# A change to a kernel

A Trainium2 kernel in raw Bass. Each change is traced through the code before it is run; then its result is given, and at the end why.

## The inputs

From the reference program:

~~~python
D_MODEL = 1024
BATCH = 1
SEQ = 256
DEPTH = 2
D_MLSTM = D_MODEL
N_MLSTM_HEADS = 4
MLSTM_HEAD_DIM = D_MLSTM // N_MLSTM_HEADS
D_CONV = D_MODEL
N_CONV_GROUPS = 8
D_MIX = D_MLSTM + D_CONV
D_IN_PROJ = 2 * D_MLSTM + 2 * D_CONV
MLSTM_CONV_K = 4
CONFORMER_CONV_K = 31
CHUNK = 128
D_FF = 4 * D_MODEL
N_ADA = 6
EPS = 1e-6
DEPTH_2 = 1
MEM_LEN = 256
RMS_EPS = 1e-6
NEG_INF = -1e30
FORCE = 1e6
POOL_WINDOWS = (2, 4, 8, 16)
POOL_GROUPS = len(POOL_WINDOWS)
POOL_GROUP_DIM = D_MODEL // 8
POOL_WIDTH = POOL_GROUPS * POOL_GROUP_DIM
NSA_HEADS = 16
NSA_KV_HEADS = 4
NSA_GROUP = NSA_HEADS // NSA_KV_HEADS
HEAD_DIM = 64
NSA_WIDTH = NSA_HEADS * HEAD_DIM
KV_WIDTH = NSA_KV_HEADS * HEAD_DIM
CMP_LEN = 32
CMP_STRIDE = 16
SEL_BLOCK = 64
N_SELECT = 16
WINDOW = 512
NSA_Q_BLOCK = 64
X_HEADS = 4
X_HEAD_DIM = 128
X_WIDTH = X_HEADS * X_HEAD_DIM
N_BUCKETS = 32
MAX_DISTANCE = 128
PEER_HEADS = 8
N_KEYS = 128
N_EXPERTS = N_KEYS * N_KEYS
PEER_QDIM = 256
PEER_HALF = PEER_QDIM // 2
def setup_inputs(seed=0):
    out = dict(first_inputs(seed))
    for name, value in second_inputs(seed + 1).items():
        if name != "x":
            out[name + "_2"] = value
    return out
def setup_inputs(seed=0):
    import zlib
    import numpy as np
    out = dict(_drawn_inputs(seed))
    spreads = {}
    factors = {'b_conv_m': 5.224,
     'g_mh': 3.716,
     'b_dw': 3.966,
     'g_cn': 2.967,
     'b_cn': 8.0,
     'pe_k_2': 64.0,
     'g_mem_2': 8.0,
     'g_ffn_2': 5.874,
     'rel_bias_2': 3.061,
     'pool_scale_2': 3.895}
    for name, (base, spread) in spreads.items():
        noise = np.random.default_rng([zlib.crc32(name.encode()), seed]).standard_normal(out[name].shape)
        drawn = base * np.exp(spread * noise) if base else spread * noise
        out[name] = __import__('jax').numpy.asarray(drawn.astype(out[name].dtype))
    for name, factor in factors.items():
        out[name] = (out[name] * factor).astype(out[name].dtype)
    return out
~~~

## The kernel

This version passes the check below. Parts that the changes do not touch are left out, as marked.

~~~python
from contextlib import ExitStack
import concourse.bass as bass
import numpy as np
from concourse import mybir
ALU = mybir.AluOpType
ACT = mybir.ActivationFunctionType
AX = mybir.AxisListType
F32 = mybir.dt.float32
U32 = mybir.dt.uint32
P = 128
T = 256
D = 1024
CT = D // P
DEPTH = 2
# ... lines 15 to 21 left out
SLOT = 2048
RING = 4
ADA_TILES = 48
ADA_FIRST = 16
# ... lines 26 to 29 left out
B_ADA, G_PRE_MIX, G_PRE_MLP, G_POST_MIX, G_POST_MLP = 0, 48, 56, 64, 72
# ... lines 31 to 33 left out
NH, G, R, HD = 16, 4, 4, 64
N_BUCKETS = 32
CMP_LEN, CMP_STRIDE = 32, 16
NCMP = (T - CMP_LEN) // CMP_STRIDE + 1
# ... lines 38 to 40 left out
PH, TOPK = 8, 16
NBUF = 12
NDIAG = 8
BATCH = 2
LAG = 2
SLOTS = 2 * PH * TOPK
SINGLES = SLOTS - 8
# ... lines 48 to 58 stand in the diff
FILL = [["pool0", "pool1"], ["gm0", "gm1"], ["gm2", "gm3"], ["gm4", "gm5"], ["gm6", "gm7"], ["gm8", "gm9"],
        ["mix", "gm10", "gm11"], ["pool_out0", "pool_out1"], ["nsa_out0", "nsa_out1"], ["nsa_out2", "nsa_out3"]]
def weight_jobs():
    jobs = []
    for l in range(DEPTH):
# ... lines 64 to 73 left out
        for j in range(16):
            jobs.append(("w_ff2", l, j))
        jobs.append(("memv1", 2, 1) if l else ("memk1", 2, 0))
    for j in ("kcmp", "vcmp", "q0", "q1", "q2", "q3", "ksel", "vsel", "kwin", "vwin", "qx0", "qx1"):
# ... lines 78 to 84 stand in the diff
    if name in ("w_in", "w_ff1"):
        return a[name][l][:, 256 * j:256 * j + 256]
    if name == "w_out":
        return a[name][l][:, P * j:P * j + P]
    if name == "w_ff2":
        return a[name][l][2048 * (j % 2):2048 * (j % 2) + 2048, P * (j // 2):P * (j // 2) + P]
    if name in ("q0", "q1", "q2", "q3"):
        starts = [512 + 256 * int(name[1]) + HD * (r + 2 * hf) for r in range(2) for hf in range(2)]
        return np.concatenate([a["w_in_2"][0][:, c:c + HD] for c in starts], axis=1)
    parts = ("kcmp", "vcmp", "ksel", "vsel", "kwin", "vwin")
    if name in parts:
        c = KV0 + 256 * parts.index(name)
        return a["w_in_2"][0][:, c:c + 256]
    base = name.rstrip("0123456789")
    j = int(name[len(base):])
    if base in ("pool", "qx", "gm"):
        c = {"pool": 0, "qx": QX0, "gm": GM0}[base] + 256 * j
        return a["w_in_2"][0][:, c:c + 256]
    if base in ("memk", "memv"):
        c = 512 * (base == "memv") + 256 * j
        return a["w_mem_kv_2"][0][:, c:c + 256]
    if base in ("pool_out", "x_out"):
        return a[f"w_{base}_2"][0][:, 512 * j:512 * j + 512]
    w = {"nsa_out": "w_nsa_out_2", "peer_q": "w_peer_q_2"}[base]
    return a[w][0][:, 256 * j:256 * j + 256]
def by_partition(w):
    k, n = w.shape
    return w.reshape(k // P, P, n).transpose(1, 0, 2).reshape(P, k // P * n)
def lay_out(a):
# ... lines 114 to 131 left out
    for m, w in enumerate(cmp):
        for lo in (0, HD):
            out["wcmp"][m, lo:lo + HD, :, lo:lo + HD] = w
# ... lines 135 to 140 stand in the diff
    for n in ("c", "b_gates", "mem_2", "rel_bias_2", "g_ffn_2", "g_final_2"):
        out[n] = a[n]
# ... lines 143 to 160 left out
def build_program(nc, a, out):
    ctx = ExitStack()
    with ctx:
        def sb(name, shape, dt=F32):
            return ctx.enter_context(nc.sbuf_tensor(name, shape, dt))
# ... lines 166 to 169 left out
        region = sb("region", [P, 32768])
        at = 0
# ... lines 172 to 183 left out
        def piece(lo, n):
            return region[:, lo:lo + n]
        gm = piece(0, 6144).rearrange("p (c t) -> p c t", t=T)
# ... lines 187 to 190 left out
        merged = piece(10240, 2048).rearrange("p (c t) -> p c t", t=T)
        q2T = piece(12288, 2048).rearrange("p (c t) -> p c t", t=T)
        cmpT = piece(14336, 1024).rearrange("p (m c t) -> p m c t", m=2, t=T)
        oxT = piece(14336, 1024).rearrange("p (c t) -> p c t", t=T)
# ... lines 195 to 210 left out
        s_sb = piece(0, 4096).rearrange("p (b c t) -> p b c t", b=PH, t=P)
        h_tok = piece(8192, 2048).rearrange("p (s d) -> p s d", s=2)
        x_tok = xT[:, :, :].rearrange("p c t -> p (c t)").rearrange("p (s d) -> p s d", s=2)
# ... lines 214 to 222 stand in the diff
        row_square = tmp[:, 2:4, :].rearrange("p c t -> p (c t)")
        aside = sb("aside", [P, SLOT + D])
        memT = aside[:, 0:SLOT].rearrange("p (c t) -> p c t", t=T)
# ... lines 226 to 232 left out
        def small_piece(lo, n, rows=P):
            return small[0:rows, lo:lo + n]
        first = sb("first", [P, 2080])
# ... lines 236 to 292 left out
        half = small_piece(256, 64).bitcast(U32).rearrange("p (c k) -> p c k", c=2)
        half_f = small_piece(320, 64).rearrange("p (c k) -> p c k", c=2)
        part = small_piece(384, 64).rearrange("p (c k) -> p c k", c=2)
        ids = small_piece(448, 256).bitcast(U32)
        half_ids = small_piece(1472, 4).bitcast(U32)
        gate = small_piece(704, 256).rearrange("p (u k) -> p u k", k=TOPK)
        gsum = sb("gsum", [P, 2 * PH])
        v_mean = gsum[:, 8:16]
        dots = small_piece(960, 256).rearrange("p (u k) -> p u k", k=TOPK)
        wgt = small_piece(1216, 256).rearrange("p (u k) -> p u k", k=TOPK)
        query_late = [aside[:, 0:SLOT], first[:, 0:SLOT], small_piece(1536, SLOT)]
        iota16 = sb("iota16", [P, TOPK])
        bias_dram = nc.dram_tensor("bias_dram", (P, NH, 512), F32, kind="Internal").ap()
        pj = [ctx.enter_context(nc.psum_tensor(f"pj{i}", [P, 2, T], F32)) for i in range(2)]
# ... lines 307 to 309 left out
        def sem(name):
            if name not in sems:
                sems[name] = ctx.enter_context(nc.semaphore(name))
            return sems[name]
        ring_full = [sem(f"ring_full{i}") for i in range(RING)]
        jobs = weight_jobs()
        job_at = {j: n for n, j in enumerate(jobs)}
# ... lines 317 to 320 left out
        MERGE_BANKS, GATE_BANK, banks = [], None, 60 * DEPTH + 1
# ... lines 322 to 324 left out
        GATE_BANK = banks
        banks += 1
        for (g, s), names in zip(UNITS, FILL):
            for k, name in enumerate(names):
# ... lines 329 to 331 left out
                elif name[:7] == "nsa_out":
                    MERGE_BANKS.append(banks % 2)
                    banks += 1
                else:
                    banks += 2 if name == "mix" else 1
# ... lines 337 to 343 stand in the diff
            sp.dma_start(c_act, a["c"].partition_broadcast(P)).then_inc(sem("c_in"), 16)
            n = 0
# ... lines 346 to 371 left out
            for n, (name, l, j) in enumerate(jobs):
                if n >= RING:
                    sp.wait_ge(sem("slot_used"), n - RING + 1)
# ... lines 375 to 377 left out
                elif name == "gm0":
                    sp.dma_start(query_late[0], a["query_late"][0]).then_inc(sem("late_in"), 16)
# ... lines 380 to 386 stand in the diff
            sp.wait_ge(sem("scores_kept"), len(UNITS))
            sp.dma_start(g_fin, a["g_final_2"].partition_broadcast(P)).then_inc(sem("late_in"), 16)
            sp.wait_ge(sem("u_used"), SLOTS)
            for n, (s, lo, hi) in enumerate(((0, 0, D), (1, 0, 512), (1, 512, D))):
                sp.wait_ge(sem("out_ready"), n + 1)
                sp.dma_start(out[0, P * s:P * s + P, lo:hi], h_tok[:, s, lo:hi]).then_inc(sem("out_done"), 16)
            sp.wait_ge(sem("out_done"), 48)
        @block.gpsimd
        def _(pool):
# ... lines 396 to 446 left out
            for s in range(2):
                n = P * (s + 1)
                src = bass.AP(tensor=bias_dram.tensor, offset=255 - P * s, ap=[[NH * 512 - 1, P], [512, NH], [1, n]])
                pool.dma_start(bias[s], src).then_inc(sem("toeplitz_in"), 16)
# ... lines 451 to 458 left out
            for j in range(3):
# ... lines 460 to 465 stand in the diff
                if n == 0 or n == 8:
# ... lines 467 to 474 stand in the diff
                    pool.wait_ge(sem("sums_open"), 2)
                if n >= NBUF:
                    pool.wait_ge(sem("v_used"), n - NBUF + 1)
                if n >= SLOTS - 2:
                    break
                nc.gpsimd.indirect_dma_start(
                    out=uv[n % NBUF], out_offset=None, in_=a["peer_uv"],
                    in_offset=bass.IndirectOffsetOnAxis(ap=ids[:, n:n + 1], axis=0)).then_inc(sem(f"uv_row{n % NBUF}"), 16)
            halves = a["peer_uv"].rearrange("n (h d) -> (n h) d", h=2)
            pool.wait_ge(sem("ids_ready"), 2 * PH + 2)
            for hf in range(2):
                for n in range(SLOTS - 2, SLOTS):
                    pool.wait_ge(sem("v_used"), n - NBUF + (3 if hf else 1))
                    i = 2 * hf + n % 2
                    nc.gpsimd.indirect_dma_start(
                        out=uv[n % NBUF][:, D * hf:D * hf + D], out_offset=None, in_=halves,
                        in_offset=bass.IndirectOffsetOnAxis(ap=half_ids[:, i:i + 1], axis=0)).then_inc(sem(f"uv_row{n % NBUF + 2 * hf}"), 16)
        @block.tensor
        def _(pe):
            bank = 0
            emptied = {"proj_drained": 0, "merge_drained": 0}
            emptied_at = []
            def take_bank(by="proj_drained", other=False):
                nonlocal bank
                if bank >= 2 and not other:
                    pe.wait_ge(sem(emptied_at[bank - 2][0]), emptied_at[bank - 2][1])
                emptied[by] += 1
                emptied_at.append((by, emptied[by]))
                bank += 1
                return pj[(bank - 1) % 2]
# ... lines 505 to 524 left out
            def norm_pair(n):
                name, half = (("memk0", 1), ("memk1", 0), ("memv1", 0), ("memv1", 1))[n]
# ... lines 527 to 546 left out
                    i.then_inc(sem("slot_used"), 1)
# ... lines 548 to 567 left out
                    i.then_inc(sem("slot_used"), 1)
            def wide(name, l, js, first_wait=None):
                if first_wait is not None:
                    banks = [take_bank(), take_bank()]
# ... lines 572 to 578 left out
                                i.then_inc(sem("slot_used"), 1)
# ... lines 580 to 584 left out
            def wide_first(js):
                banks = [take_bank(), take_bank()]
# ... lines 587 to 591 left out
                        i.then_inc(sem("slot_used"), 1)
# ... lines 593 to 599 left out
            for l in range(DEPTH):
# ... lines 601 to 752 left out
                        i.then_inc(sem("slot_used"), 1)
# ... lines 754 to 769 left out
                for c in range(CT):
                    at = 2 * (c % 4) + c // 4
# ... lines 772 to 798 left out
                    i.then_inc(sem("slot_used"), 1)
# ... lines 800 to 802 left out
            def columns(name, src, by="proj_drained", k_tiles=CT, tiles=(0, 1), last=True):
                w = second_slot(name).rearrange("p (k n) -> p k n", k=k_tiles)
                b = take_bank(by)
                for n, m in enumerate(tiles):
                    for k in range(k_tiles):
                        i = nc.tensor.matmul(b[:, n, :], w[:, k, P * m:P * m + P], src[:, k, :], start=(k == 0), stop=(k == k_tiles - 1))
                if last:
                    i.then_inc(sem("slot_used"), 1)
                else:
                    i.then_inc(sem("half_slot"), 1)
# ... lines 813 to 818 left out
                i.then_inc(sem("slot_used"), 1)
# ... lines 820 to 826 left out
                        i.then_inc(sem("slot_used"), 1)
# ... lines 828 to 833 left out
                i.then_inc(sem("slot_used"), 1)
# ... lines 835 to 847 left out
            for m in range(2):
                for k in range(CT):
                    i = nc.tensor.matmul(pair[0][:, m, :], w[:, k, P * m:P * m + P], hT[:, k, :], start=(k == 0), stop=(k == CT - 1))
                    if m and k == CT - 1:
                        i.then_inc(sem("slot_used"), 1)
                    i = nc.tensor.matmul(pair[1][:, 0, 48 * m:48 * m + 48], hT[:, k, P * m:P * m + P], wgn[:, k, :], start=(k == 0), stop=(k == CT - 1))
                if m == 0:
                    pe.wait_ge(sem("cmp_kept"), 1)
                    for n in range(2):
                        lo, hi = 32 * n, 32 * n + 2 * NCMP
# ... lines 858 to 860 left out
            def scores(u):
# ... lines 862 to 864 left out
                if g == "x":
                    for h in range(XH):
                        i = nc.tensor.matmul(st[:, h, :], qxT[:, h, P * s:P * s + P], kxT[:, h, :], start=True, stop=True)
                    i.then_inc(sem("scores2_made"), 1)
# ... lines 869 to 875 left out
                compressed(0).then_inc(sem("scores2_made"), 1)
# ... lines 877 to 881 left out
                pe.wait_ge(sem("scores2_made"), 2 * u + 1)
                compressed(HD).then_inc(sem("scores2_made"), 1)
# ... lines 884 to 886 left out
            columns("qx1", hT)
            pe.wait_ge(sem("cmp_kept"), 2)
            for g in range(2):
# ... lines 890 to 900 stand in the diff
                spare = ms[1].rearrange("p a t -> p (a t)")
                pe.wait_ge(sem("probs_ready"), u + 1)
# ... lines 903 to 935 left out
            def fill(name):
# ... lines 937 to 944 left out
                elif name[:8] == "pool_out":
                    pe.wait_ge(sem("mix_kept"), 1)
                    columns(name, poolT, by="merge_drained", k_tiles=4, last=False)
                    columns(name, poolT, by="merge_drained", k_tiles=4, tiles=(2, 3))
                elif name[:7] == "nsa_out":
                    pe.wait_ge(sem("o_kept"), 2 * G)
                    columns(name, oT, by="merge_drained")
                else:
                    columns(name, hT)
            for u in range(len(UNITS)):
                if u + 1 < len(UNITS):
                    scores(u + 1)
                fill(FILL[u][0])
# ... lines 958 to 982 stand in the diff
                for hf in range(2):
                    i = nc.tensor.matmul(acc[:, s, 512 * hf:512 * hf + 512], ident[:, :], x_tok[:, s, 512 * hf:512 * hf + 512], start=True, stop=False)
                i.then_inc(sem("sums_open"), 1)
            def to_channels(s):
                for hf in range(2):
                    pe.wait_ge(sem("tok_ready"), 3 * s + hf + 1)
                    b = take_bank().rearrange("p a t -> p (a t)")
                    for c in range(4):
# ... lines 991 to 997 stand in the diff
                    pe.wait_ge(sem("sub_scores_kept"), h)
                for s in tiles:
# ... lines 1000 to 1012 left out
            def peer_query(j, part):
                nonlocal query_bank
                late = j - (PH - 3)
                if late < 0:
                    w = second_slot(f"peer_q{j}").rearrange("p (k n) -> p k n", k=CT)
                else:
                    pe.wait_ge(sem("late_in"), 64)
                    w = query_late[late].rearrange("p (k n) -> p k n", k=CT)
                if part == 0:
                    query_bank = take_bank()
                m, k0 = part // 2, 4 * (part % 2)
                for k in range(k0, k0 + 4):
                    i = nc.tensor.matmul(query_bank[:, m, :], w[:, k, P * m:P * m + P], hT[:, k, :], start=(k == 0), stop=(k == CT - 1))
# ... lines 1026 to 1039 stand in the diff
            open_sums(1)
            pe.wait_ge(sem("sub_scores_kept"), 1)
            sub_scores(0, (1,))
# ... lines 1043 to 1051 stand in the diff
                    pe.wait_ge(sem(f"uv_row{m % NBUF + 2}"), 16 * (m // NBUF + 1))
                for hf in range(2):
                    i = nc.tensor.matmul(acc[:, u % 2, 512 * hf:512 * hf + 512], diag[:, m % NDIAG, :], uv[m % NBUF][:, D + 512 * hf:D + 512 * hf + 512],
# ... lines 1055 to 1059 left out
        def _(act):
            steps = 0
            def link(i):
                nonlocal steps
                steps += 1
                i.then_inc(sem("act_step"), 1)
                act.wait_ge(sem("act_step"), steps)
# ... lines 1067 to 1070 left out
            def std_x():
# ... lines 1072 to 1074 left out
                nc.scalar.activation(x_inv, x_pos, ACT.Sqrt, bias=eps_col[:, 0:1], scale=1.0 / D).then_inc(sem("x_std"), 1)
            def norm_pair(n):
                act.wait_ge(sem("sums_kept"), n + 1)
                nc.scalar.activation(y_inv, y_sum, ACT.Sqrt, bias=eps_col[:, 0:1], scale=1.0 / D).then_inc(sem("y_std"), 1)
# ... lines 1079 to 1096 left out
                    act.wait_ge(sem("slot_used"), job_at[job] + 1)
# ... lines 1098 to 1111 left out
            def drain_y(l, which, c, job, other=None):
                nonlocal bank
                n = 2 * l + which - 2
                act.wait_ge(sem("slot_used"), job_at[job] + 1)
                src = (other or pj[bank % 2])[:, 0, :]
# ... lines 1117 to 1126 left out
            def keep_mem(name, half, src):
                act.wait_ge(sem("slot_used"), job_at[(name, 2, half)] + 1)
                j = int(name[4:])
                dst = kxT[:, 2 * j + half, :] if name[:4] == "memk" else vx[:, half, 256 * j:256 * j + 256]
# ... lines 1131 to 1230 left out
                    act.wait_ge(sem("slot_used"), job_at[("w_ff1", l, j)] + 1)
# ... lines 1232 to 1241 left out
            def drain2(dst, name, func=ACT.Copy, shape=None):
                nonlocal bank
                act.wait_ge(sem("slot_used"), job_at[(name, 2, 0)] + 1)
                src = pj[bank_of()][:, :, :]
                if shape:
                    src = src.rearrange("p a t -> p (a t)")
                bank += 1
                return nc.scalar.activation(dst, src, func).then_inc(sem("proj_drained"), 1)
            merged_banks = 0
# ... lines 1251 to 1254 left out
                act.wait_ge(sem("slot_used"), job_at[(name, 2, 0)] + 1)
# ... lines 1256 to 1332 left out
            for u, (g, s) in enumerate(UNITS):
# ... lines 1334 to 1336 left out
                if g != "x":
                    turned += 1
                    act.wait_ge(sem("turned"), turned)
                    nc.scalar.copy(pcmpT[0:nb, :, :].rearrange("p r t -> p (r t)"), spare[0:nb, :]).then_inc(sem("spare_kept"), 1)
                for m in range(1 if g == "x" else 2):
                    for j in range(2 if g == "x" else s + 1):
                        turned += 1
                        act.wait_ge(sem("turned"), turned)
                        dst = probsT[:, m, j].rearrange("p r t -> p (r t)")
                        if g == "x" and j == 0:
                            nc.scalar.copy(dst, spare).then_inc(sem("spare_kept"), 1)
                            continue
                        nc.scalar.copy(dst, pj[bank_of()][:, :, :].rearrange("p a t -> p (a t)")).then_inc(sem("proj_drained"), 1)
# ... lines 1350 to 1361 left out
                else:
                    i = nc.scalar.copy(oT[:, 2 * g:2 * g + 2, P * s:P * s + P], o[:, 0, :].rearrange("p (a t) -> p a t", a=2))
                i.then_inc(sem("proj_drained"), 1)
# ... lines 1365 to 1371 stand in the diff
                nonlocal bank
                act.wait_ge(sem("slot_used"), job_at[("peer_q1", 2, 0)] + j)
                nc.scalar.copy(qpT[:, 2 * j:2 * j + 2, :], pj[bank_of()][:, :, :]).then_inc(sem("qp_kept"), 1)
# ... lines 1375 to 1377 left out
            def keep_scores(j):
                act.wait_ge(sem("sub_scores"), j + 2)
                nc.scalar.copy(s_sb[:, j].rearrange("p c t -> p (c t)"), ms[j % 2][:, :, :].rearrange("p a t -> p (a t)")).then_inc(sem("sub_scores_kept"), 1)
# ... lines 1381 to 1385 left out
            def weigh(g):
                first, size = GROUPS[g]
                u, k = divmod(first, TOPK)
                act.wait_ge(sem("u_used"), first + size)
                nc.scalar.activation(wgt[:, u, k:k + size], dots[:, u, k:k + size], ACT.Gelu, scale=row_inv[:, u % 2:u % 2 + 1]).then_inc(sem("gelu_done"), 1)
            def diagonals(g):
                first, size = GROUPS[g]
                act.wait_ge(sem("wgt_ready"), g + 1)
                for m in range(first, first + size):
                    u, k = divmod(m, TOPK)
# ... lines 1396 to 1403 stand in the diff
                    act.wait_ge(sem("tok_turned"), 2 * s + hf + 1)
                    nc.scalar.copy(hT[:, 4 * hf:4 * hf + 4, P * s:P * s + P], pj[bank_of()][:, :, :].rearrange("p a t -> p (a t)").rearrange("p (c t) -> p c t", t=P)).then_inc(sem("hp_ready"), 1)
# ... lines 1406 to 1409 left out
                link(nc.scalar.activation(row_square, acc[:, s, 0:512], ACT.Square, accum_out=mstat[:, 0, s:s + 1]))
                link(nc.scalar.activation(mstat[:, 1, s:s + 1], mstat[:, 1, s:s + 1], ACT.Identity, bias=eps_col[:, 0:1], scale=1.0 / D))
# ... lines 1412 to 1426 stand in the diff
                act.wait_ge(sem("v_used"), (2 * PH - 1 + s) * TOPK)
                link(nc.scalar.activation(h_tok[:, s, :], acc[:, s, :], ACT.Square, accum_out=mstat[:, 0, s:s + 1]))
                nc.scalar.activation(mstat[:, 1, s:s + 1], mstat[:, 0, s:s + 1], ACT.Sqrt, bias=eps_col[:, 0:1], scale=1.0 / D).then_inc(sem("row_std"), 1)
            for u in range(2 * PH):
                if u:
                    gate_exp(u)
# ... lines 1433 to 1443 stand in the diff
                    if u == 2 * PH - 1 and (first + size) % TOPK == 6:
                        final_std(0)
            nc.scalar.activation(gsum[:, 0:1], eps_col[:, :], ACT.Sqrt)
# ... lines 1447 to 1452 left out
            nc.scalar.activation(mstat[:, 1, 1:2], mstat[:, 0, 1:2], ACT.Sqrt, bias=mstat[:, 1, 0:1], scale=1.0 / D).then_inc(sem("row_std"), 1)
        @block.vector
        def _(dve):
            steps = 0
            invs = 0
            def count(i):
                nonlocal steps
                steps += 1
                i.then_inc(sem("dve_step"), 1)
                return steps
            def link(i):
                dve.wait_ge(sem("dve_step"), count(i))
# ... lines 1465 to 1502 left out
                        dve.wait_ge(sem("dve_step"), made)
# ... lines 1504 to 1524 left out
                    dve.wait_ge(sem("dve_step"), scaled[c])
# ... lines 1526 to 1530 left out
            last = {}
# ... lines 1532 to 1537 left out
                        dve.wait_ge(sem("dve_step"), last[c])
# ... lines 1539 to 1559 left out
            def ada_tile(w, at=None):
                nonlocal ada_at
                at = ada_at if at is None else at
# ... lines 1563 to 1573 left out
            def ada_chunks(count_):
                first = (ada_at - ADA_FIRST) // 2
# ... lines 1576 to 1582 left out
            def modulation(l, first, last_col, kinds):
                dve.wait_ge(sem("ada_used"), ADA_TILES * l + last_col)
                link(nc.vector.tensor_tensor(modc[:, l, first:last_col], mod_sum[:, ADA_TILES * l + first:ADA_TILES * l + last_col], pc[:, l, B_ADA + first:B_ADA + last_col], ALU.add))
                for n in kinds:
                    src, g, one = ((8, G_PRE_MIX, 1.0), (32, G_PRE_MLP, 1.0), (16, G_POST_MIX, 0.0), (40, G_POST_MLP, 0.0))[n]
# ... lines 1588 to 1652 left out
                    dve.wait_ge(sem("dve_step"), scaled[b])
# ... lines 1654 to 1691 left out
            for m in range(2):
                for g in range(2):
                    for hf in range(2):
                        src = cmpT[:, m, g, 16 * hf:16 * hf + 16 * NCMP].rearrange("p (c i) -> p c i", i=16)
# ... lines 1696 to 1713 left out
            def merge(job, tiles, branch, how):
                nonlocal merge_jobs
                sm, v, b = job
                dve.wait_ge(sem(sm), v)
                src = pj[b][:, :, :]
                g = gm[:, CT * branch + tiles:CT * branch + tiles + 2, :]
                dst = merged[:, tiles:tiles + 2, :]
                if how == "first":
                    i = nc.vector.tensor_tensor(dst, src, g, ALU.mult)
                    return i.then_inc(sem("merge_drained"), 1)
                link(nc.vector.tensor_tensor(g, src, g, ALU.mult))
                nc.vector.tensor_tensor(dst, dst, g, ALU.add).then_inc(sem("merge_drained"), 1)
# ... lines 1726 to 1729 left out
                dve.wait_ge(sem("scores2_made"), min(2 * u + 2, 2 * G + u + 1))
# ... lines 1731 to 1768 left out
            def pool_windows():
# ... lines 1770 to 1772 left out
                src = poolT
                for k in range(4):
                    sh, dst = 1 << k, win[k % 2]
                    nc.vector.tensor_copy(dst[:, k:4, 0:sh], src[:, k:4, 0:sh])
                    link(nc.vector.tensor_tensor(dst[:, k:4, sh:T], src[:, k:4, sh:T], src[:, k:4, 0:T - sh], ALU.add))
                    src = dst
# ... lines 1779 to 1793 left out
            for u in range(len(UNITS)):
# ... lines 1795 to 1797 left out
                    scaled_scores(u + 1)
                if u == 1:
# ... lines 1800 to 1814 stand in the diff
                    lo = 512 * hf
                    nc.vector.tensor_tensor(h_tok[:, s, lo:lo + 512], acc[:, s, lo:lo + 512], g_ffn[:, lo:lo + 512], ALU.mult).then_inc(sem("tok_ready"), 1)
            def invert_row(s):
                dve.wait_ge(sem("row_std"), 2 * s + 2)
                nc.vector.reciprocal(row_inv[:, s:s + 1], mstat[:, 1, s:s + 1]).then_inc(sem("tok_ready"), 1)
# ... lines 1820 to 1830 left out
            def ids_of(u, at, n, wide=TOPK):
                h, t = divmod(u, 2)
                tf = top_f[:, 2 * t:2 * t + 2, 0:wide]
                lo, hi = TOPK * t + at, TOPK * t + at + n
# ... lines 1835 to 1841 stand in the diff
                link(i)
                link(nc.vector.tensor_tensor(e, e, tf.unsqueeze(2).broadcast_to([P, 2, n, wide]), ALU.mult))
                link(nc.vector.tensor_reduce(part[:, :, lo:hi], e, AX.X, ALU.add))
                nc.vector.scalar_tensor_tensor(ids[:, TOPK * u + at:TOPK * u + at + n], part[:, 0, lo:hi], float(P), part[:, 1, lo:hi],
                                               ALU.mult, ALU.add).then_inc(sem("ids_ready"), 1)
            def retrieve_ids(u):
# ... lines 1848 to 1850 left out
                if u == 2 * PH - 1:
                    dve.wait_ge(sem("ids_ready"), 2 * PH + 1)
                    link(nc.vector.tensor_scalar(half_ids[:, 0:2], ids[:, SLOTS - 2:SLOTS], 2.0, None, ALU.mult))
                    nc.vector.tensor_scalar(half_ids[:, 2:4], half_ids[:, 0:2], 1.0, None, ALU.add).then_inc(sem("ids_ready"), 1)
# ... lines 1855 to 1872 left out
            link(nc.vector.tensor_tensor(grid.rearrange("p (i j) -> p i j", i=8), top_v[:, 0, 0:8].unsqueeze(2).broadcast_to([P, 8, 8]),
                                         top_v[:, 1, 0:8].unsqueeze(1).broadcast_to([P, 8, 8]), ALU.add))
            nc.vector.tensor_copy(top_f[:, 0:2, 0:8], top_i[:, 0:2, 0:8])
# ... lines 1876 to 1881 stand in the diff
            for c in range(2):
                i = nc.vector.max(top_v[:, c, 8:16], s_sb[:, 0, c, :])
# ... lines 1884 to 1889 left out
            link(nc.vector.match_replace(cand[:, 0, :], best[:, 0, 0:8], cand[:, 0, :], -3.0e38))
            link(nc.vector.max(best[:, 0, 8:16], cand[:, 0, :]))
# ... lines 1892 to 1926 stand in the diff
            final_norm(1)
def kernel(**inputs):
# ... lines 1929 to 1949 left out
~~~

## The check

Each version is built for the chip and then run in the instruction-level simulator with its race detector on. The run must end, and the outputs must be finite and agree with the reference within bounds. A version can fail by a data race, a semaphore race, a deadlock, NaN or inf, wrong values, a read of memory that it has not written, or a refusal by the build. The simulator fills memory that was never written with NaN and refuses most reads of bytes that still belong to an earlier tile.

## Change 1, to the kernel above

~~~diff
--- before.py
+++ after.py
@@ -48,11 +48,15 @@
 GROUPS = [(m, BATCH) for m in range(0, SINGLES, BATCH)] + [(m, 1) for m in range(SINGLES, SLOTS)]
 WEIGHED = {n: [] for n in range(SLOTS)}
 for g, (m, size) in enumerate(GROUPS):
-    WEIGHED[m + size - 1 + (LAG if m + LAG < SINGLES else 1 if m < SINGLES + 2 else 0)].append((g, m, size))
+    if not 0 < m < 6:
+        WEIGHED[m + size - 1 + (LAG if 0 < m and m + LAG < SINGLES else 4 if m == 0 else 1 if m < SINGLES + 2 else 0)].append((g, m, size))
 AHEAD = 2
-QUERY_AT = {h: 2 * TOPK * (h - AHEAD) + (8 if h > AHEAD else 20) if h >= AHEAD else 0 for h in range(1, PH)}
-SCORES_AT = {h: QUERY_AT[h] + (10 if h >= AHEAD else 6) for h in range(1, PH)}
-RETRIEVED = {u: [TOPK * (u - AHEAD) + k for k in (3, 7, 11)] for u in range(4, 2 * PH)} | {1: [4, 5, 6], 2: [13, 15, 17], 3: [22, 26, 30]}
+QUERY_AT = {h: 2 * TOPK * (h - AHEAD) + (8 if h > AHEAD else 20) if h >= AHEAD else 6 for h in range(1, PH)}
+QUERY_STEPS = {h: [QUERY_AT[h] + k for k in ((0, 1, 2, 3) if h >= AHEAD else (0, 0, 3, 6))] for h in range(1, PH)}
+SCORES_AT = {h: QUERY_AT[h] + (10 if h >= AHEAD else 9) for h in range(1, PH)}
+QUERY_KEPT = {h: QUERY_AT[h] + (6 if h >= AHEAD else 8) for h in range(1, PH)}
+OPENING, AT_ONCE = 6, (1, 2)
+RETRIEVED = {u: [TOPK * (u - AHEAD) + k for k in (3, 7, 11)] for u in range(4, 2 * PH)} | {1: [OPENING] * 3, 2: [18, 19, 20], 3: [22, 26, 30]}
 WIDE = 48
 G_MIX2, G_MEM2, POOL_SC2 = 0, 8, 16
 UNITS = [(g, s) for g in range(G) for s in range(2)] + [("x", 0), ("x", 1)]
@@ -78,7 +82,6 @@
         jobs.append((j, 2, 0))
     for names in FILL:
         jobs += [(j, 2, 0) for j in names if j != "mix"]
-    jobs += [(f"x_out{j}", 2, 0) for j in range(2)]
     jobs += [(f"peer_q{j}", 2, 0) for j in range(1, PH - 3)]
     return jobs
 def job_columns(a, name, l, j):
@@ -135,6 +138,7 @@
     out["wpg"] = a["w_pool_grp_2"][0].transpose(1, 0, 2)
     out["sub_cols"] = a["peer_sub_keys_2"][0].transpose(3, 0, 1, 2).reshape(P, 2 * PH, P)
     out["w_o"] = np.stack([by_partition(a["w_o_2"][0][:, 256 * j:256 * j + 256]) for j in range(4)])
+    out["x_out"] = np.stack([by_partition(job_columns(a, f"x_out{j}", 2, 0)) for j in range(2)])
     out["query0"] = by_partition(job_columns(a, "peer_q0", 2, 0))
     out["query_late"] = np.stack([by_partition(job_columns(a, f"peer_q{j}", 2, 0)) for j in range(PH - 3, PH)])
     out["peer_uv"] = np.concatenate([a["peer_u_2"][0], a["peer_v_2"][0]], axis=1)
@@ -214,9 +218,10 @@
         w_q0 = piece(26624, 2048).rearrange("p (k n) -> p k n", k=CT)
         g_ffn = tmp[:, 4:8, :].rearrange("p c t -> p (c t)")
         w_o = [piece(lo, SLOT).rearrange("p (k n) -> p k n", k=CT) for lo in (28672, 12288, 20480, 24576)]
-        uv = [piece(lo, 2 * D) for lo in (4096, 6144, 14336, 16384, 18432, 22528, 12288, 20480, 24576, 10240, 26624)]
+        uv = [piece(lo, 2 * D) for lo in (18432, 22528, 6144, 14336, 16384, 4096, 12288, 20480, 24576, 10240, 26624)]
         uv += [xT[:, :, :].rearrange("p c t -> p (c t)")]
-        FREE = 6
+        w_x_out = [piece(lo, SLOT).rearrange("p (k n) -> p k n", k=4) for lo in (6144, 15360)]
+        X_FREE, GM_FREE, W_O_FREE = 2, 5, 6
         eq = piece(28672, 1024)
         diag = piece(29696, 1024).rearrange("p (b q) -> p b q", b=NDIAG)
         cand = tmp[:, 0:2, :]
@@ -337,7 +342,7 @@
                 if k == 0:
                     banks += 1 if g == "x" else 2 * (s + 1)
             banks += 1
-        MERGE_BANKS += [(banks + k) % 2 for k in range(4)]
+        X_BANK = banks
         block = ctx.enter_context(nc.Block())
         @block.sync
         def _(sp):
@@ -380,7 +385,7 @@
                 elif name == "gm2":
                     sp.wait_ge(sem("x_ready"), 2 * DEPTH * CT)
                     sp.dma_start(query_late[1], a["query_late"][1]).then_inc(sem("late_in"), 16)
-                elif name == "x_out1":
+                elif name == "nsa_out3":
                     sp.wait_ge(sem("scores_kept"), 2 * G)
                     sp.wait_ge(sem("mix_kept"), 1)
                     sp.dma_start(query_late[2], a["query_late"][2]).then_inc(sem("late_in"), 16)
@@ -460,6 +465,9 @@
                 pool.dma_start(w_o[j], a["w_o"][j].rearrange("p (k n) -> p k n", k=CT)).then_inc(sem("w_o_in"), 16)
             pool.dma_start(w_q0, a["query0"].rearrange("p (k n) -> p k n", k=CT)).then_inc(sem("retrieval_in"), 16)
             pool.dma_start(subT, a["sub_cols"]).then_inc(sem("retrieval_in"), 16)
+            pool.wait_ge(sem("scores2_made"), 2 * G + len(UNITS))
+            for j in range(2):
+                pool.dma_start(w_x_out[j], a["x_out"][j].rearrange("p (k n) -> p k n", k=4)).then_inc(sem("retrieval_in"), 16)
             pool.wait_ge(sem("turned_kept"), 10)
             pool.dma_start(w_o[3], a["w_o"][3].rearrange("p (k n) -> p k n", k=CT)).then_inc(sem("w_o_in"), 16)
             for n in range(2 * PH * TOPK):
@@ -467,8 +475,12 @@
                     pool.wait_ge(sem("ids_ready"), n // 8 + 1)
                 elif n % TOPK == 0:
                     pool.wait_ge(sem("ids_ready"), n // TOPK + 2)
-                if n == FREE:
-                    pool.wait_ge(sem("acc_made"), 2)
+                if n == X_FREE:
+                    pool.wait_ge(sem("half_slot"), 6)
+                elif n == GM_FREE:
+                    pool.wait_ge(sem("merge_drained"), 12)
+                elif n in (W_O_FREE, W_O_FREE + 1, W_O_FREE + 2):
+                    pool.wait_ge(sem("acc_made"), n - W_O_FREE + 3)
                 elif n == NBUF - 2:
                     pool.wait_ge(sem("query0_made"), 2)
                 elif n == NBUF - 1:
@@ -890,11 +902,12 @@
                 i = nc.tensor.transpose(ms[1][0:NCMP, 1, P * g:P * g + P], cmpv[:, g, :], ident[:, :])
             i.then_inc(sem("cmp_made"), 1)
             acc = st.rearrange("p c t -> p (c t)").rearrange("p (s d) -> p s d", s=2)
-            def turn_residual(s):
+            def turn_residual(s, lo=0, hi=CT):
                 pe.wait_ge(sem("scores_kept"), 8 + 2 * (1 - s))
-                for c in range(CT):
+                for c in range(lo, hi):
                     i = nc.tensor.matmul(acc[:, s, P * c:P * c + P], xT[:, c, P * s:P * s + P], ident[:, :], start=(c % 4 == 0), stop=False)
-                i.then_inc(sem("x_turned"), 1)
+                if hi == CT:
+                    i.then_inc(sem("x_turned"), 1)
             def turn(u):
                 g, s = UNITS[u]
                 pb = probs[u % 2]
@@ -958,25 +971,27 @@
                 turn(u)
                 for name in FILL[u][1:]:
                     fill(name)
-                if u == 8:
-                    turn_residual(1)
                 values(u)
             turn_residual(0)
             pe.wait_ge(sem("o_kept"), len(UNITS))
-            for j in range(2):
-                columns(f"x_out{j}", oxT, by="merge_drained", k_tiles=4, last=False)
-                columns(f"x_out{j}", oxT, by="merge_drained", k_tiles=4, tiles=(2, 3))
-            mixed_out = 0
-            def mix_out(s, count):
-                nonlocal mixed_out
-                for n in range(mixed_out, mixed_out + count):
-                    j, k = divmod(n % (4 * CT), CT)
-                    if n in (0, 4, 6):
-                        pe.wait_ge(sem("merge_drained"), {0: 10, 4: 11, 6: 12}[n])
-                    i = nc.tensor.matmul(acc[:, s, 256 * j:256 * j + 256], merged[:, k, P * s:P * s + P], w_o[j][:, k, :], start=False, stop=(j % 2 == 1 and k == CT - 1))
-                    if k == CT - 1 and j == 3:
-                        i.then_inc(sem("acc_made"), 1)
-                mixed_out += count
+            pe.wait_ge(sem("retrieval_in"), 64)
+            def x_out(s):
+                for j in range(2):
+                    b = take_bank("merge_drained").rearrange("p a t -> p (a t)")
+                    for m in range(4):
+                        for k in range(4):
+                            i = nc.tensor.matmul(b[:, P * m:P * m + P], w_x_out[j][:, k, P * m:P * m + P], oxT[:, k, P * s:P * s + P], start=(k == 0), stop=(k == 3))
+                    i.then_inc(sem("half_slot"), 1)
+            x_out(0)
+            def mix_out(s):
+                for half in range(2):
+                    pe.wait_ge(sem("merge_drained"), 9 + 2 * s + half)
+                    for j in range(4):
+                        for k in range(4 * half, 4 * half + 4):
+                            i = nc.tensor.matmul(acc[:, s, 256 * j:256 * j + 256], merged[:, k, P * s:P * s + P], w_o[j][:, k, :],
+                                                 start=False, stop=(j % 2 == 1 and k == CT - 1))
+                        if half and (s or j == 3):
+                            i.then_inc(sem("acc_made"), 1)
             def open_sums(s):
                 pe.wait_ge(sem("tok_ready"), 3 * s + 2)
                 pe.wait_ge(sem("x_tok_kept"), s + 1)
@@ -991,7 +1006,7 @@
                         i = nc.tensor.transpose(b[:, P * c:P * c + P], h_tok[:, s, 512 * hf + P * c:512 * hf + P * c + P], ident[:, :])
                     i.then_inc(sem("tok_turned"), 1)
                     if s == 0 and hf == 0:
-                        mix_out(1, 1)
+                        turn_residual(1, 2, 4)
             def sub_scores(h, tiles=(0, 1)):
                 pe.wait_ge(sem("qp_kept"), h + 1 + tiles[-1] if h == 0 else h + 2)
                 if h >= 2:
@@ -1026,14 +1041,15 @@
                 if part == 3:
                     i.then_inc(sem("slot_used"), 1)
             pe.wait_ge(sem("w_o_in"), 64)
-            mix_out(0, 4 * CT)
-            pe.wait_ge(sem("retrieval_in"), 32)
-            mix_out(1, 2)
+            mix_out(0)
+            turn_residual(1, 0, 2)
             to_channels(0)
             first_query(0)
-            mix_out(1, 1)
+            turn_residual(1, 4, 6)
             sub_scores(0, (0,))
-            mix_out(1, 4 * CT - 4)
+            turn_residual(1, 6, CT)
+            x_out(1)
+            mix_out(1)
             open_sums(0)
             to_channels(1)
             first_query(1)
@@ -1043,9 +1059,10 @@
             for m in range(2 * PH * TOPK):
                 u, k = divmod(m, TOPK)
                 for head in range(1, PH):
-                    if 0 <= m - QUERY_AT[head] < 4:
-                        peer_query(head, m - QUERY_AT[head])
-                    elif m == SCORES_AT[head]:
+                    for part, at in enumerate(QUERY_STEPS[head]):
+                        if m == at:
+                            peer_query(head, part)
+                    if m == SCORES_AT[head]:
                         sub_scores(head)
                 pe.wait_ge(sem("diag_ready"), m + 1)
                 if m >= SLOTS - 2:
@@ -1365,7 +1382,7 @@
                 bank += 1
                 act.wait_ge(sem("proj_drained"), bank)
                 act.sem_inc(sem("o_kept"), 1)
-            merged_banks += 4
+            merged_banks += 2
             nc.scalar.activation(warm[:, :], eps_col[:, :], ACT.Sqrt)
             acc = st.rearrange("p c t -> p (c t)").rearrange("p (s d) -> p s d", s=2)
             def keep_query(j):
@@ -1396,8 +1413,11 @@
                     if m >= NDIAG:
                         act.wait_ge(sem("v_used"), m - NDIAG + 1)
                     nc.scalar.activation(diag[:, m % NDIAG, :], ident[:, :], ACT.Copy, scale=wgt[:, u, k:k + 1]).then_inc(sem("diag_ready"), 1)
+            def keep_rows(s):
+                act.wait_ge(sem("x_turned"), 2)
+                nc.scalar.copy(x_tok[:, s, :], acc[:, s, :]).then_inc(sem("x_tok_kept"), 1)
             for s in range(2):
-                act.wait_ge(sem("acc_made"), s + 1)
+                act.wait_ge(sem("acc_made"), 1 + 4 * s)
                 link(nc.scalar.activation(row_square, acc[:, s, 512:D], ACT.Square, accum_out=mstat[:, 1, s:s + 1]))
                 act.sem_inc(sem("row_std"), 1)
                 for hf in range(2):
@@ -1412,15 +1432,17 @@
                 nc.scalar.activation(mstat[:, 1, s:s + 1], mstat[:, 0, s:s + 1], ACT.Sqrt, bias=mstat[:, 1, s:s + 1], scale=1.0 / D).then_inc(sem("row_std"), 1)
                 if s:
                     gate_exp(0)
-                act.wait_ge(sem("x_turned"), 2)
-                nc.scalar.copy(x_tok[:, s, :], acc[:, s, :]).then_inc(sem("x_tok_kept"), 1)
                 if s:
+                    keep_rows(1)
                     weigh(0)
                 act.wait_ge(sem("query0_made"), s + 1)
                 nc.scalar.copy(qpT[:, 0:2, P * s:P * s + P], pj[bank_of()][:, :, 0:P]).then_inc(sem("qp_kept"), 1)
                 act.wait_ge(sem("qp_kept"), s + 1)
                 act.sem_inc(sem("proj_drained"), 1)
                 bank += 1
+                if s == 0:
+                    keep_rows(0)
+                    merged_banks += 2
             act.wait_ge(sem("sub_scores"), 2)
             nc.scalar.copy(s_sb[:, 0, 2:4, :], ms[0][:, 1, :].rearrange("p (q t) -> p q t", q=2)).then_inc(sem("sub_scores_kept"), 1)
             def final_std(s):
@@ -1433,11 +1455,14 @@
                 for g, (first, size) in enumerate(GROUPS):
                     if first // TOPK != u:
                         continue
-                    if g:
+                    if g and g not in AT_ONCE:
                         weigh(g)
                     diagonals(g)
+                    if g == 0:
+                        for early in AT_ONCE:
+                            weigh(early)
                     for head in range(1, PH):
-                        if first + size == QUERY_AT[head] + 6:
+                        if first + size == QUERY_KEPT[head]:
                             keep_query(head)
                         elif first + size == (SCORES_AT[head] + 2) // 2 * 2:
                             keep_scores(head)
@@ -1800,15 +1825,20 @@
                     pool_windows()
                 for name in FILL[u][1:]:
                     merge_fill(name)
-            for j in range(2):
-                for k in range(2):
-                    done = ("half_slot", 2 + j + 1, MERGE_BANKS[8 + 2 * j + k]) if k == 0 else ("slot_used", job_at[(f"x_out{j}", 2, 0)] + 1, MERGE_BANKS[8 + 2 * j + k])
-                    merge(done, 4 * j + 2 * k, 2, "more")
-            dve.wait_ge(sem("merge_drained"), 12)
+            def merge_x(s, j):
+                dve.wait_ge(sem("half_slot"), 2 + 2 * s + j + 1)
+                src = pj[(X_BANK + 5 * s + j) % 2].rearrange("p a t -> p (a t)").rearrange("p (m t) -> p m t", t=P)
+                g = gm[:, 2 * CT + 4 * j:2 * CT + 4 * j + 4, P * s:P * s + P]
+                dst = merged[:, 4 * j:4 * j + 4, P * s:P * s + P]
+                link(nc.vector.tensor_tensor(g, src, g, ALU.mult))
+                nc.vector.tensor_tensor(dst, dst, g, ALU.add).then_inc(sem("merge_drained"), 1)
+            merge_x(0, 0)
+            merge_x(0, 1)
+            dve.wait_ge(sem("merge_drained"), 10)
             acc = st.rearrange("p c t -> p (c t)").rearrange("p (s d) -> p s d", s=2)
             dve.wait_ge(sem("g_ffn_in"), 16)
             def norm_tokens(s):
-                dve.wait_ge(sem("acc_made"), s + 1)
+                dve.wait_ge(sem("acc_made"), 1 + 4 * s)
                 for hf in range(2):
                     if hf:
                         dve.wait_ge(sem("row_std"), 2 * s + 1)
@@ -1835,7 +1865,7 @@
                 nc.vector.tensor_single_scalar(half[:, 0, lo:hi], pos[:, t, at:at + n], 4 if wide == TOPK else 3, ALU.logical_shift_right)
                 link(nc.vector.tensor_single_scalar(half[:, 1, lo:hi], pos[:, t, at:at + n], wide - 1, ALU.bitwise_and))
                 link(nc.vector.tensor_copy(half_f[:, :, lo:hi], half[:, :, lo:hi]))
-                e = eq[:, 512 * t:512 * t + 2 * wide * n].rearrange("p (q k j) -> p q k j", q=2, j=wide)
+                e = (eq[:, 512 * t:512 * t + 2 * wide * n] if u else cand[:, 1, 0:2 * wide * n]).rearrange("p (q k j) -> p q k j", q=2, j=wide)
                 for q in range(2):
                     i = nc.vector.tensor_tensor(e[:, q], half_f[:, q, lo:hi].unsqueeze(2).broadcast_to([P, n, wide]),
                                                 iota16[:, 0:wide].unsqueeze(1).broadcast_to([P, n, wide]), ALU.is_equal)
@@ -1876,6 +1906,7 @@
             link(nc.vector.max(best[:, 0, 0:8], grid))
             link(nc.vector.max_index(pos[:, 0, 0:8], best[:, 0, 0:8], grid))
             ids_of(0, 0, 8, 8)
+            merge_x(1, 0)
             for c in range(2):
                 i = nc.vector.match_replace(s_sb[:, 0, c, :], top_v[:, c, 0:8], scores0[:, c, :], -3.0e38)
             link_to(i, "sub_scores_kept", 1)
@@ -1892,35 +1923,44 @@
             link(nc.vector.max_index(pos[:, 0, 8:16], best[:, 0, 8:16], cand[:, 0, :]))
             gate_of(0)
             ids_of(0, 8, 8)
+            merge_x(1, 1)
             invert_row(0)
-            norm_tokens(1)
             def final_norm(s):
                 dve.wait_ge(sem("row_std"), s + 5)
                 link(nc.vector.reciprocal(mstat[:, 1, s:s + 1], mstat[:, 1, s:s + 1]))
                 for lo, hi in ((0, D),) if s == 0 else ((0, 512), (512, D)):
                     nc.vector.scalar_tensor_tensor(h_tok[:, s, lo:hi], acc[:, s, lo:hi], mstat[:, 1, s:s + 1], g_fin[:, lo:hi], ALU.mult, ALU.mult).then_inc(sem("out_ready"), 1)
+            def dot(n):
+                u, k = divmod(n, TOPK)
+                dve.wait_ge(sem(f"uv_row{n % NBUF}"), 16 * (n // NBUF + 1))
+                row = uv[n % NBUF][:, 0:D]
+                nc.vector.tensor_tensor_reduce(row, row, h_tok[:, u % 2, :], 1.0, 0.0, ALU.mult, ALU.add, dots[:, u, k:k + 1]).then_inc(sem("u_used"), 1)
+            def weights_of(g):
+                first, size = GROUPS[g]
+                u, k = divmod(first, TOPK)
+                dve.wait_ge(sem("gelu_done"), g + 1)
+                if k == 0:
+                    link(nc.vector.reciprocal(gsum[:, u:u + 1], gsum[:, u:u + 1]))
+                nc.vector.scalar_tensor_tensor(wgt[:, u, k:k + size], wgt[:, u, k:k + size], gsum[:, u:u + 1], gate[:, u, k:k + size],
+                                               ALU.mult, ALU.mult).then_inc(sem("wgt_ready"), 1)
             for n in range(SLOTS):
-                if n == 1:
+                if n == 4:
+                    norm_tokens(1)
                     invert_row(1)
                 for coming in range(1, 2 * PH):
                     tops, pairs, numbers = RETRIEVED[coming]
                     if n == tops:
                         retrieve_tops(coming)
-                    elif n == pairs:
+                        if n == OPENING:
+                            for g in AT_ONCE:
+                                weights_of(g)
+                    if n == pairs:
                         retrieve_pairs(coming)
-                    elif n == numbers:
+                    if n == numbers:
                         retrieve_ids(coming)
-                u, k = divmod(n, TOPK)
-                dve.wait_ge(sem(f"uv_row{n % NBUF}"), 16 * (n // NBUF + 1))
-                row = uv[n % NBUF][:, 0:D]
-                nc.vector.tensor_tensor_reduce(row, row, h_tok[:, u % 2, :], 1.0, 0.0, ALU.mult, ALU.add, dots[:, u, k:k + 1]).then_inc(sem("u_used"), 1)
+                dot(n)
                 for g, first, size in WEIGHED[n]:
-                    u, k = divmod(first, TOPK)
-                    dve.wait_ge(sem("gelu_done"), g + 1)
-                    if k == 0:
-                        link(nc.vector.reciprocal(gsum[:, u:u + 1], gsum[:, u:u + 1]))
-                    nc.vector.scalar_tensor_tensor(wgt[:, u, k:k + size], wgt[:, u, k:k + size], gsum[:, u:u + 1], gate[:, u, k:k + size],
-                                                   ALU.mult, ALU.mult).then_inc(sem("wgt_ready"), 1)
+                    weights_of(g)
                 if n == SLOTS - TOPK + 11:
                     dve.wait_ge(sem("late_in"), 64)
                     final_norm(0)
~~~

### Trace

1. Hunks in order.
 - Schedule: `WEIGHED` skips m=2,4 and moves group 0; `QUERY_STEPS`, `QUERY_KEPT`, `AT_ONCE` and `RETRIEVED` are new or altered.
 - Jobs: `x_out` leaves the ring and becomes `out["x_out"]`.
 - Region: `uv` reordered, `w_x_out` at 6144 and 15360, new gates `X_FREE`, `GM_FREE`, `W_O_FREE`; `X_BANK`.
 - SP: `query_late[2]` moves to `nsa_out3`.
 - Pool: two `w_x_out` loads on `retrieval_in`, new gates.
 - PE: `turn_residual` in pieces, `x_out(s)` and `mix_out(s)` per token half, `QUERY_STEPS`.
 - ACT: `keep_rows`, `acc_made` 1 and 5, early `weigh`.
 - DVE: `merge_x`, `e` in `cand[:, 1]`, `norm_tokens(1)` at n=4, `weights_of`.

2. `half_slot`. The two `pool_out` names give 2. `x_out(0)` gives 3, 4 and `x_out(1)` gives 5, 6. `merge_x(s, j)` waits for 3+2s+j, so 3, 4, 5, 6. Pool's wait for 6 means that every `x_out` read is finished. Counts agree.

3. `merge_drained`. Four banks of `pool_out` and four of `nsa_out` make 8; `merge_x` gives 9, 10, 11, 12. `mix_out` waits for 9+2s+half: 9, 10, then 11, 12. `take_bank("merge_drained")` records 9, 10 and 11, 12 in the same order. Half 0 reads merged tiles 0-3, which j=0 writes. The `GM_FREE` wait for 12 matches too.

4. `acc_made`. `if half and (s or j == 3)`: s=0 gives 1; s=1 gives 2, 3, 4, 5 for j=0..3. ACT and DVE wait for 1+4s = 1, 5. Pool waits at n=6, 7, 8 for 3, 4, 5: `uv[6]` at 12288 is w_o[1] (done at 3), `uv[7]` at 20480 is w_o[2] (4), `uv[8]` at 24576 is w_o[3] (5). `uv[9]` over `merged` follows 5 on Pool. Each buffer is released by its own reader.

5. Do the other `uv` buffers collide? `uv[2]` (6144), `uv[3]` (14336-16384: `oxT` and part of w_x_out[1]) and `uv[4]` (16384) come after `half_slot` 6. `uv[5]` (4096-6144) is gm branch 2, last read by `merge_x(1, 1)`, hence the wait for 12. `uv[0]` and `uv[1]` (18432, 22528) touch no `w_x_out`, `w_o`, `oxT` or `merged`. `uv[10]` keeps `query0_made` 2 and `uv[11]` keeps `sums_open` 2. `s_sb` ends at 4096, below branch 2.

6. Banks. From X_BANK=B: `x_out(0)` takes B, B+1; `to_channels(0)` B+2, B+3; `first_query(0)` one, B+4, as ACT's single `bank += 1` suggests; `x_out(1)` B+5, B+6. `pj[(X_BANK + 5 * s + j) % 2]` agrees. B+6 waits for the drain of B+4, which ACT increments before `keep_rows(0)`. B+7 and B+8 wait for merge_drained 11 and 12. ACT adds 2 to `merged_banks` twice, leaving parity sound.

7. Shapes. A weight piece is 4x512 = 2048 columns. The bank `[P, 512]` holds four 128-token tiles, read as (m t) with m=4 and t=128; gm `2*CT+4*j` for four tiles matches. Four start/stop groups run one after another in a bank; the Trainium skill's PSUM page says `first_mm` clears bits and not data, so finished tiles stay.

8. `acc[:, 1]`. `turn_residual(1, ...)` runs (0,2), (2,4), (4,6), (6,8). `start=(c % 4 == 0)` clears each 2 KiB bank once, at c=0 and c=4; the other columns find clear bits and overwrite. All precede `mix_out(1)`, which only accumulates. Only the last piece increments `x_turned`, to 2.

9. Does `x_tok` overwrite xT too early? `keep_rows` waits for `x_turned` 2, when all transposes of xT are finished. For s=0 ACT gets there after giving qp_kept 1, which `sub_scores(0, (0,))` needs, so there is no cycle. `keep_rows(1)` comes after acc_made 5. `open_sums` waits for `x_tok_kept` and `tok_ready` 3s+2.

10. Is `w_x_out` loaded over live data? Pool waits for `scores2_made` 8+10 = 18, the total of 16 NSA and 2 x increments, all after `scores(9)`. The owners of 6144-8192 and 15360-17408 in that phase are in lines left out. `retrieval_in` reaches 64 with four loads; PE waits for 64 before `x_out(0)`. The three earlier `w_o` loads come before, w_o[3] after, and scores(9) needs none of them.

11. `query_late[2]` now goes with `nsa_out3`. The ring wait there implies pool_out1 used rather than nsa_out1. The explicit waits, scores_kept 8 and mix_kept 1, remain. Whether values(7) still reads small 1536-3584 is in lines left out. For liveness, unit 7 needs only weights issued before. `late_in` still totals 64.

12. `eq` (28672) lies in w_o[0], which `mix_out(1)` still reads during `ids_of(0, ...)`. Closed by `if u else cand[:, 1, 0:2 * wide * n]`: 2·8·8 = 128, then 2·16·8 = 256, exactly the width of `cand[:, 1]`. `row_square` is tmp 2-3, no overlap. For u=1 at n=6 DVE has passed acc_made 5 at n=4; `diag` is first written by ACT after 5. The place of `grid` is left out.

13. Cycle through n=4? Dots 0-3 need ids_ready 1 and half_slot 6, neither needing `norm_tokens(1)`. WEIGHED[0..4] are empty: group 0 lands at 0+2-1+4 = 5, group 3 at 9. At n=4 `norm_tokens(1)` gives tok_ready 4, 5 (hf 1 on row_std 3, given by ACT after acc_made 5); PE turns, ACT copies and gives row_std 4, `invert_row(1)` gives 6. `mix_out(1)` needs merge_drained 12, given before the loop. No cycle.

14. n=5: u_used 6, then `weights_of(0)` waits for gelu_done 1; ACT's `weigh(0)` needs only u_used 2. ACT then does `first_query(1)`'s copy, the head-0 scores, diagonals(0), and weigh(1), weigh(2) with u_used 4 and 6, both met. n=6: `retrieve_tops(1)`, then gelu_done 2 and 3. Group 3's weigh wants u_used 8, from dots 6 and 7; `weights_of(3)` comes at n=9. `wgt_ready` stays in group order.

15. Head 1: steps 6, 6, 9, 12; part 3 is issued at m=12 before PE waits for diag 13. `keep_query(1)` follows diagonals 12, 13 (14 = QUERY_KEPT). sub_scores at m=15 precedes the wait for diag 16, and `keep_scores(1)` fires at 16. Its group 7 weights come at n=17, and retrieval of unit 2 starts at 18, so DVE is not stuck. Pool n=16 wants ids_ready 3, given at n=6; n=32 wants 4, given at n=20. Heads 2 and up keep their old offsets.

16. PSUM sharing: in norm_tokens(1) DVE reads columns 0-511 while ACT squares 512-1023, and row_std 3 and tok_turned swap them; `keep_rows` comes after both. Data reads of merged by `mix_out(0)` are token columns 0-127, while `merge_x(1, ·)` writes 128-255.

17. Weighing: all printed counts, banks and aliases close. The riskiest new access is the early `w_x_out` load over region columns, guarded by `pool.wait_ge(sem("scores2_made"), 2 * G + len(UNITS))`; after it, the earlier `query_late[2]` load. Both touch owners not shown, so a data race is the leading alternative. The forecast is that the version passes.

Verdict before the run: it passes the check (chance of passing: 77 in 100).

### Result

The version passed the check. It also gave the right result on a Trainium2 chip.

## Why change 1 passed

A near version failed with a data race:

~~~text
RaceCondition: Single-core race (core 0)
WRITE(region) without proper synchronization with prior op READ(region) which is PE instruction #3379, but this WRITE is only synchronized with PE instructions through #3362.
Prior Instruction I-5683 :  PE Matmult wait:S[merge_drained]>=11 out=[dt.float32@st_set+1024:[[2048, 128], [1, 256]]] in=[dt.float32@region_set+28672:[[32768, 128], [1, 256]], dt.float32@region_set+10368:[[32768, 128], [1, 128]]] start_tensor_calc=False stop_tensor_calc=False tile_size=(128, 128) tile_position=(0, 0) 
[cut]
~~~

From that version to this one:

~~~diff
--- before.py
+++ after.py
@@ -57,5 +57,5 @@
 QUERY_KEPT = {h: QUERY_AT[h] + (6 if h >= AHEAD else 8) for h in range(1, PH)}
 OPENING, AT_ONCE = 6, (1, 2)
-RETRIEVED = {u: [TOPK * (u - AHEAD) + k for k in (3, 7, 11)] for u in range(4, 2 * PH)} | {1: [OPENING] * 3, 2: [17, 19, 20], 3: [22, 26, 30]}
+RETRIEVED = {u: [TOPK * (u - AHEAD) + k for k in (3, 7, 11)] for u in range(4, 2 * PH)} | {1: [OPENING] * 3, 2: [18, 19, 20], 3: [22, 26, 30]}
 WIDE = 48
 G_MIX2, G_MEM2, POOL_SC2 = 0, 8, 16
@@ -1866,5 +1866,5 @@
                 link(nc.vector.tensor_single_scalar(half[:, 1, lo:hi], pos[:, t, at:at + n], wide - 1, ALU.bitwise_and))
                 link(nc.vector.tensor_copy(half_f[:, :, lo:hi], half[:, :, lo:hi]))
-                e = eq[:, 512 * t:512 * t + 2 * wide * n].rearrange("p (q k j) -> p q k j", q=2, j=wide)
+                e = (eq[:, 512 * t:512 * t + 2 * wide * n] if u else cand[:, 1, 0:2 * wide * n]).rearrange("p (q k j) -> p q k j", q=2, j=wide)
                 for q in range(2):
                     i = nc.vector.tensor_tensor(e[:, q], half_f[:, q, lo:hi].unsqueeze(2).broadcast_to([P, n, wide]),
~~~

The tightest place is the scratch area of `ids_of`. `eq = piece(28672, 1024)` lies on `w_o[0]`, also at 28672. Before the change the four matmuls of `mix_out(1)` that read the columns under `eq` (j=0, k=0 to 3) came before `sub_scores(0, (0,))`. This change moves all of `mix_out(1)` after unit 0's first retrieval, so those columns are still live while DVE works on head 0. `e = (eq[...] if u else cand[:, 1, 0:2 * wide * n])` sends unit 0 to `cand`: 2·8·8 = 128 columns, then 2·16·8 = 256.

The near version used `eq` for every unit. Its message names a PE matmul reading `region_set+28672` (`w_o[0]`, k=0) and `region_set+10368` (`merged`, 10240+128, token half 1), writing `st_set+1024` and waiting for merge_drained 11: the first matmul of `mix_out(1)`.

The writer is not named, but the numbers place it. If each matmul counts as one, #3363 to #3378 are the 16 matmuls of `x_out(1)` with j=1, and #3362 is the last with j=0, which gives half_slot 5. DVE waits for 5 in `merge_x(1, 0)`, the source of 11, and for 6 only in `merge_x(1, 1)`. The write through `eq` between those two is in `ids_of(0, 8, 8)`. `ids_of(0, 0, 8, 8)` precedes that increment, so its write is ordered before that matmul but overwrites weights that it still needs; the message does not report this.

For u=1, DVE has passed `acc_made` 5. The rule, that a write needs proper synchronization with earlier reads, comes from the message; the aliasing comes from the code.

The move of unit 2's tops from 17 to 18 is separate. At 17 they would precede `weights_of(7)`, on which `keep_scores(1)` depends: a likely cycle, which the near run did not report, since it failed on the race.

The trace in hindsight. The forecast was right. Step 12 decided it: it named `eq` over `w_o[0]` under `mix_out(1)` and the `if u else cand` line, which is the near version's fault. Step 15 also covers the other differing line: group 7's weights at n=17, unit 2's retrieval at 18. Steps 10, 11 and 12 rested partly on left-out lines: the owners of 6144-8192 and 15360-17408, the last readers under `query_late[2]`, and the place of `grid`. The pass settles these for the checker, and the correct chip run agrees. Step 17 ranked the `w_x_out` load as riskiest, while the near run shows the scratch overlap of step 12 as the place that actually broke.

To carry over. When a change delays the last reader of a weight buffer, list every scratch view that aliases the buffer and check each write to it, on other engines too, against a wait that follows that reader.
